# A change to a kernel

A Trainium2 kernel in Tile. Each change is traced through the code before it is run; then its result is given, and at the end why.

## The inputs

From the reference program:

~~~python
D_MODEL = 1024
BATCH = 1
SEQ = 4096
DEPTH = 1
D_MIX = D_MODEL
HEAD_DIM = 64
N_HEADS = 8
N_KV_HEADS = 2
Q_PER_KV = N_HEADS // N_KV_HEADS
D_ATTN = N_HEADS * HEAD_DIM
D_KV = N_KV_HEADS * HEAD_DIM
WINDOW = 128
BLOCK = 128
N_GM_GROUPS = 8
GM_GROUP_DIM = 64
D_GM = N_GM_GROUPS * GM_GROUP_DIM
CHUNK = 128
D_IN = D_ATTN + 2 * D_KV + D_ATTN + 3 * D_GM
EPS = 1e-6
NEG_INF = -1e30
kernel_name = "hymba_style_bidir_attn_gmlp_hybrid"
_first_inputs = setup_inputs
_narrow_inputs = setup_inputs
_drawn_inputs = setup_inputs
def setup_inputs(seed: int = 0) -> dict:
    key = jax.random.key(seed)
    ks = jax.random.split(key, 12)
    f32 = jnp.float32
    x = jax.random.normal(ks[0], (BATCH, SEQ, D_MODEL), f32)
    c = jax.random.normal(ks[1], (BATCH, D_MODEL), f32)
    w_ada = jax.random.normal(ks[2], (DEPTH, D_MODEL, 3 * D_MODEL), f32) * D_MODEL ** -0.5
    b_ada = jax.random.normal(ks[3], (DEPTH, 3 * D_MODEL), f32) * 0.02
    norm_gain = 1.0 + 0.01 * jax.random.normal(ks[4], (DEPTH, D_MODEL), f32)
    w_in = jax.random.normal(ks[5], (DEPTH, D_MODEL, D_IN), f32) * D_MODEL ** -0.5
    q_gain = 1.0 + 0.01 * jax.random.normal(ks[6], (DEPTH, HEAD_DIM), f32)
    k_gain = 1.0 + 0.01 * jax.random.normal(ks[7], (DEPTH, HEAD_DIM), f32)
    sink = jax.random.normal(ks[8], (DEPTH, N_HEADS), f32) * 0.5
    w_s = jax.random.normal(ks[9], (DEPTH, N_GM_GROUPS, CHUNK, CHUNK), f32) * (0.5 * CHUNK ** -0.5)
    b_s = 1.0 + 0.01 * jax.random.normal(ks[10], (DEPTH, N_GM_GROUPS, CHUNK), f32)
    w_out = jax.random.normal(ks[11], (DEPTH, D_MIX, D_MODEL), f32) * D_MIX ** -0.5
    return {"x": x, "c": c, "w_ada": w_ada, "b_ada": b_ada, "norm_gain": norm_gain,
            "w_in": w_in, "q_gain": q_gain, "k_gain": k_gain, "sink": sink,
            "w_s": w_s, "b_s": b_s, "w_out": w_out}
def setup_inputs(seed=0):
    import zlib
    import numpy as np
    out = dict(_first_inputs(seed))
    spreads = {}
    factors = {'norm_gain': 8.0, 'q_gain': 8.0, 'k_gain': 8.0, 'sink': 8.0, 'b_s': 8.0}
    for name, (base, spread) in spreads.items():
        noise = np.random.default_rng([zlib.crc32(name.encode()), seed]).standard_normal(out[name].shape)
        drawn = base * np.exp(spread * noise) if base else spread * noise
        out[name] = __import__('jax').numpy.asarray(drawn.astype(out[name].dtype))
    for name, factor in factors.items():
        out[name] = (out[name] * factor).astype(out[name].dtype)
    return out
def setup_inputs(seed=0):
    out = dict(_narrow_inputs(seed))
    wider = {'norm_gain': 3.51, 'q_gain': 6.61, 'k_gain': 7.17, 'b_s': 6.65}
    for name, times in wider.items():
        mean = out[name].mean()
        out[name] = (mean + times * (out[name] - mean)).astype(out[name].dtype)
    return out
def setup_inputs(seed=0):
    import zlib
    import numpy as np
    out = dict(_drawn_inputs(seed))
    spreads = {}
    factors = {}
    for name, (base, spread) in spreads.items():
        noise = np.random.default_rng([zlib.crc32(name.encode()), seed]).standard_normal(out[name].shape)
        drawn = base * np.exp(spread * noise) if base else spread * noise
        out[name] = __import__('jax').numpy.asarray(drawn.astype(out[name].dtype))
    for name, factor in factors.items():
        out[name] = (out[name] * factor).astype(out[name].dtype)
    return out
~~~

## The kernel

This version passes the check below. Parts that the changes do not touch are left out, as marked.

~~~python
import math
from contextlib import ExitStack
import concourse.bass as bass
import concourse.tile as tile
from concourse import mybir
from concourse.masks import make_identity
F32 = mybir.dt.float32
F32R = mybir.dt.float32r
AF = mybir.ActivationFunctionType
ALU = mybir.AluOpType
AX = mybir.AxisListType
PSUM = bass.MemoryType.PSUM
DRAM = bass.MemoryType.DRAM
P = 128
S = 4096
D = 1024
KC = D // P
NB = S // P
NH = 8
NKV = 2
QPK = NH // NKV
HD = 64
NG = 8
DA = NH * HD
DKV = NKV * HD
DG = NG * HD
C1 = 2 * DA + 2 * DKV
C2 = 3 * DG
EPS = 1e-6
MASKED = -1e34
TUNE = dict(pin0=4, pin1=4, pinx=1, pinb=1, sqb=2, gfb=3, pk=3, pq=0, pg=0, bg0=4, vm=[[], ["v0", "v1", "g0", "g1",
# ... lines 32 to 35 left out
def body(tc, x, xT, c, cT, w_adaT, b_adaT, w_gate, b_gate, ngT, w_in, q_gain, k_gain, sink, wsT, bsT, w_out, out):
    nc = tc.nc
    V, A, G, T = nc.vector, nc.scalar, nc.gpsimd, nc.tensor
    ctx = ExitStack()
    const = ctx.enter_context(tc.tile_pool(name="const", bufs=1))
    dram = ctx.enter_context(tc.tile_pool(name="dram", bufs=1, space=DRAM))
    yT = [[dram.tile([P, 4, P], F32, name=f"yT{b}_{h}") for h in range(2)] for b in range(NB)]
    chained = [False]
    def pe(ins):
        if chained[0]:
            tc.keep_in_program_order(ins)
    def mm(ps, lhsT, rhs, start, stop):
        pe(T.matmul(ps, lhsT, rhs, start=start, stop=stop))
    def tr(ps, src):
        pe(T.transpose(ps, src, ident))
    def flat(t):
        return t.rearrange("p a b -> p (a b)")
    ident = const.tile([P, P], F32, name="ident")
    ones = const.tile([P, P], F32, name="ones")
    mhalf = const.tile([P, 16], F32, name="mhalf")
    rstd = const.tile([P, NB], F32, name="rstd")
    gcol = const.tile([P, KC], F32, name="gcol")
    shift = const.tile([P, KC], F32, name="shift")
    scol = const.tile([P, KC], F32, name="scol")
    scolg = const.tile([P, KC], F32, name="scolg")
    bada = const.tile([P, 2, KC], F32, name="bada")
    ng = const.tile([P, KC], F32, name="ng")
    bias2 = const.tile([P, C2], F32, name="bias2")
    def rsqrt_mean(dst, src, n, width):
        V.tensor_scalar(dst, src, 1.0 / n, EPS, ALU.mult, ALU.add)
        G.tensor_tensor(dst, dst, mhalf[:, :width], ALU.pow)
    def proj_ops(ps, n, xh, xl, wh, wl, c0, first=True, last=True):
        def one(k, j):
            l, r = ((xh, wh), (xh, wl), (xl, wh))[j]
            mm(ps[:, :n], l[k] if isinstance(l, list) else l[:, k], r[k][:, c0 : c0 + n], first and k == 0 and j == 0, last and k == KC - 1 and j == 2)
        return [[(lambda k=k, j=j: one(k, j)) for j in range(3)] for k in range(KC)]
    def split_x(pool, xr, b, eng, bufs=2, pin=False):
        xh = pool.tile([P, KC, P], F32R, tag="xh", name=f"xh{b}", bufs=bufs)
        xl = pool.tile([P, KC, P], F32R, tag="xl", name=f"xl{b}", bufs=bufs)
        A.copy(xh, xr)
        ins = eng.tensor_tensor(xl, xr, xh.bitcast(F32), ALU.subtract)
        if pin:
            tc.keep_in_program_order(ins)
        return xh, xl
    def load_xT(pool, b, bufs=2, tail=False):
        t = pool.tile([P, KC, P], F32, tag="xraw", name=f"xraw{b}" + "v" * tail, bufs=bufs)
        nc.sync.dma_start(t, xT[b])
        return t
    ps_mm, ps_s, ps_t, ps_o = (
        ctx.enter_context(tc.tile_pool(name=f"ps_{t}", bufs=2, space=PSUM)) for t in ("mm", "s", "t", "o")
    )
    turn = [0]
    def bank(kinds, name):
        t = kinds[turn[0] % len(kinds)]
        turn[0] += 1
        pool = {"m": ps_mm, "s": ps_s, "t": ps_t, "o": ps_o}[t]
        return pool.tile([P, 512], F32, tag="mm" if t == "m" else t, name=name)
    p1 = ExitStack()
    base = ctx.enter_context(tc.tile_pool(name="base", bufs=1))
    right = ExitStack()
    wr = right.enter_context(tc.tile_pool(name="w1", bufs=1, side="right"))
    CA = DA + 2 * DKV
    w1h, w1l, wgh, wgl = [], [], [], []
    for k in range(KC):
        w1h.append(wr.tile([P, CA], F32R, name=f"w1h{k}"))
        w1l.append(wr.tile([P, CA], F32R, name=f"w1l{k}"))
    for k in range(KC):
        wgh.append(base.tile([P, DA], F32R, tag=f"h{k}", name=f"wgh{k}"))
        wgl.append(base.tile([P, DA], F32R, tag=f"l{k}", name=f"wgl{k}"))
    bias1 = base.tile([P, C1], F32, tag="bias1", name="bias1")
    ap = base
    cp = p1.enter_context(tc.tile_pool(name="c1", bufs=1))
    negd = cp.tile([P, 3, 3, P], F32, name="negd")
    pow2 = cp.tile([P, NH + NKV], F32, name="pow2")
    kgain = cp.tile([P, HD], F32, name="kgain")
    nsink = cp.tile([P, NH], F32, name="nsink")
    sinkb = cp.tile([P, NH], F32, name="sinkb")
    kT = [[cp.tile([P, 3, P], F32R, name=f"kT{j}_{i}") for i in range(2)] for j in range(NKV)]
# ... lines 114 to 116 left out
    NS = 3
    LAG = 3
    def load1(b):
        d = blk.setdefault(b, {})
        d["xr"] = load_xT(ap, b)
        load_tok(b)
    def load_tok(b, pool=None):
        d = blk[b]
        xt = (pool or ap).tile([P, D], F32, tag="xtok", name=f"xtok{b}", bufs=1)
        ins = nc.sync.dma_start(xt, x[b * P : (b + 1) * P])
        if b >= NS and TUNE["pinx"]:
            tc.keep_in_program_order(ins)
        d["xt"] = xt
    def stats1(b):
        xt = blk[b]["xt"]
        A.activation(xt, xt, AF.Square, accum_out=rstd[:, b : b + 1])
        rsqrt_mean(rstd[:, b : b + 1], rstd[:, b : b + 1], D, 1)
    def split1(b):
        blk[b]["xh"], blk[b]["xl"] = split_x(ap, blk[b]["xr"], b, G, pin=TUNE["pin0"] <= b <= TUNE["pin1"])
    def post(b, n, ps):
        {"k": post_kv, "q": post_q, "g": post_g}[n](b, ps)
    def main1(b, n, ps, done):
        w, wh, wl, c0, cost = {
            "k": (2 * DKV, w1h, w1l, DA, 109),
            "q": (DA, w1h, w1l, 0, 216),
            "g": (DA, wgh, wgl, 0, 216),
        }[n]
        fs = [f for kk in proj_ops(ps, w, blk[b]["xh"], blk[b]["xl"], wh, wl, c0) for f in kk]
        if done:
            last = fs[-1]
            fs[-1] = lambda: (last(), done(b, n, ps))
        return [(cost, f) for f in fs]
    def mains1(i):
        parts = []
        if NS <= i < NB:
            parts = [(i, n) for n in TUNE["order"]]
        if i == NB - 1:
            parts.remove((i, "g"))
        if i == NB:
            parts = [(NB - 1, "g")]
        if i >= NB:
            parts += [(f, "f") for f in TUNE["vm"][i - NB]]
        ops = []
        for b, n in parts:
            if n == "f":
                ops += main_f(b)
            else:
                ps = ps_mm.tile([P, 512], F32, tag="mm", name=f"p{n}{b}")
                ops += main1(b, n, ps, post)
        return ops
    NC = 4
    xs, w2, vfs, gfs = {}, {}, {}, {}
    raws2, n_split, sqs = {}, {"x": 0, "v": 0, "g": 0}, []
    fill = [f for part in TUNE["vm"] for f in part]
    last_use = {int(f[1]): n for n, f in enumerate(fill)}
    def load_v(b):
        if b < NC:
            raws2[b] = load_xT(base, b, tail=True)
    def split_v(b):
        while n_split["x"] < NC and (n_split["x"] < 2 or last_use[n_split["x"] - 2] < b):
            n = n_split["x"]
            xs[n] = split_x(base, raws2[n], f"{n}v", G)
            n_split["x"] += 1
            load_v(n + 2)
    def split_wf(n, upto):
        while n_split[n] < min(upto, KC // 2):
            n_split[n] += 1
            split_w2(n, n_split[n] - 1)
    def evac_v(b, ps):
        vfs[b] = vr.tile([P, NG, HD], F32, tag="vf", name=f"vf{b}", bufs=NC)
        V.scalar_tensor_tensor(flat(vfs[b]), ps, rstd[:, b : b + 1], bias2[:, DG : 2 * DG], ALU.mult, ALU.add)
    def evac_g(b, ps):
        if b < 2:
            gfs[b] = base.tile([P, DG], F32, tag="bgw", name=f"gfm{b}", bufs=2)
        else:
            if b == 2:
                t = base.tile([P, D], F32, tag="xtok", name="gfm23", bufs=1)
                gfs[2], gfs[3] = t[:, :DG], t[:, DG:]
        V.scalar_tensor_tensor(gfs[b], ps, rstd[:, b : b + 1], bias2[:, 2 * DG :], ALU.mult, ALU.add)
    def norm_v(b, sq):
        vf = vfs[b]
        A.activation(sq, vf, AF.Square)
        ss = base.tile([P, NG], F32, tag="ssv", name=f"ssv{b}", bufs=4)
        V.tensor_reduce(ss, sq, axis=AX.X, op=ALU.add)
        rsqrt_mean(ss, ss, HD, NG)
        V.tensor_mul(vf, vf, ss.unsqueeze(2).to_broadcast([P, NG, HD]))
    def fill_norm(b):
        if not sqs:
            sqs.append(base.tile([P, C1], F32, tag="bias1", name="sqs"))
        norm_v(b, sqs[0][:, (b % 2) * DG : (b % 2 + 1) * DG].rearrange("p (g d) -> p g d", g=NG))
    def main_f(f):
        n, b = f[0], int(f[1])
        ps = ps_mm.tile([P, 512], F32, tag="mm", name=f"p{n}2_{b}")
        box = {}
        def start():
            split_v(fill.index(f))
            split_wf(n, KC)
            box["f"] = [q for kk in proj_ops(ps, DG, *xs[b], *w2[n], 0) for q in kk]
        def end():
            if n == "v":
                evac_v(b, ps)
                if TUNE["vn"]:
                    fill_norm(b)
            else:
                evac_g(b, ps)
            split_v(fill.index(f) + 1)
        ops = [(0, start)] + [(216, lambda n=n: box["f"][n]()) for n in range(3 * KC)]
        return ops + [(0, end)]
    with tc.tile_pool(name="start", bufs=1) as st:
        scb = st.tile([P, D], F32, name="scb")
        qgain = st.tile([P, HD], F32, name="qgain")
# ... lines 228 to 232 left out
        G.memset(pow2[:, NH:], 1.0)
        nc.sync.dma_start(scb, c.to_broadcast([P, D]))
        A.activation(scb, scb, AF.Silu)
        nc.sync.dma_start(scolg, cT)
        A.activation(scolg, scolg, AF.Silu)
        nc.sync.dma_start(bada, b_adaT)
        nc.sync.dma_start(ng, ngT)
        V.tensor_scalar_add(bada[:, 1], bada[:, 1], 1.0)
        def ada_col(part, k, dst):
            w = st.tile([P, D], F32, tag="wada", name=f"wada{part}_{k}", bufs=4)
            r0 = part * D + k * P
            nc.sync.dma_start(w, w_adaT[r0 : r0 + P])
            V.tensor_tensor_reduce(w, w, scb, 1.0, 0.0, ALU.mult, ALU.add, dst[:, k : k + 1])
        pss = {}
        for p, t, names in ((ps_mm, "mm", ("pkk",)), (ps_s, "s", ("q0", "q1")), (ps_t, "t", ("g0", "g1")), (ps_o, "o", ("pk2", "q2"))):
            for n in names:
                pss[n] = p.tile([P, 512], F32, tag=t, name=f"start_{n}")
# ... lines 250 to 254 left out
        def start_x(b):
# ... lines 256 to 258 left out
            else:
                xh, xl = [], []
                for i in range(2):
                    t = [base.tile([P, KC // 2, P], (F32, F32R, F32R)[j], tag=("ph", "ph", "pl")[j], name=f"x2{i}{j}", bufs=4)
# ... lines 263 to 270 left out
                proj_ops(pss[b, n], w, blk[b]["xh"], blk[b]["xl"], wh, wl, c0, n != "k" or b != 1, n != "k" or b != 0)
# ... lines 272 to 274 left out
        def masks():
            tmp = st.tile([P, D], F32, tag="xtok", name="tmp", bufs=1)
# ... lines 277 to 290 left out
        def bias_step(k):
            ada_col(0, k, shift)
            sk, (raw, rawg) = shift[:, k : k + 1], raws[k]
            V.tensor_add(sk, sk, bada[:, 0, k : k + 1])
            if k == 0:
                V.tensor_scalar_mul(bias1[:, :CA], raw, sk)
                A.activation(bias1[:, CA:], rawg, AF.Copy, scale=sk)
            else:
                V.scalar_tensor_tensor(bias1[:, :CA], raw, sk, bias1[:, :CA], ALU.mult, ALU.add)
                t = base.tile([P, 2, DA], F32, tag="qT", name=f"tb{k}", bufs=2)[:, 0]
                A.activation(t, rawg, AF.Copy, scale=sk)
                G.tensor_tensor(bias1[:, CA:], bias1[:, CA:], t, ALU.add)
        xr0 = None
        def scale_step(k):
# ... lines 305 to 308 left out
            raw = st.tile([P, CA], F32, tag="raw", name=f"w1raw{k}", bufs=4)
            tag, bufs = ("th", 1) if k % 4 == 3 else ("gf", 3)
            rawg = base.tile([P, DA], F32, tag=tag, name=f"wgraw{k}", bufs=bufs)
# ... lines 312 to 321 left out
        for k in range(KC):
# ... lines 323 to 326 left out
            t = base.tile([P, DA], F32, tag="qf", name=f"tg{k}", bufs=2)
# ... lines 328 to 358 left out
    hq = p1.enter_context(tc.tile_pool(name="q1", bufs=1, reuse_waits="tile"))
    hp = p1.enter_context(tc.tile_pool(name="h1", bufs=2, reuse_waits="tile"))
    def alloc_qk(b):
        d = blk[b]
        if "ss" not in d:
            d["ss"] = hp.tile([P, NH + NKV], F32, tag="ss", name=f"ss{b}")
            d["sq"] = hq.tile([P, NH + NKV, HD], F32, tag="sq", name=f"sq{b}", bufs=TUNE["sqb"])
    def post_kv(b, pk):
# ... lines 367 to 369 left out
        kvf = hq.tile([P, 2, NKV, HD], F32, tag="kvf", name=f"kvf{b}", bufs=2)
# ... lines 371 to 376 left out
        vs = hp.tile([P, NKV, 2, HD], F32R, tag="vs", name=f"vs{b}", bufs=5)
# ... lines 378 to 385 left out
    def post_q(b, pq):
        d = blk[b]
        rs = rstd[:, b : b + 1]
        qf = base.tile([P, NH, HD], F32, tag="qf", name=f"qf{b}", bufs=2)
        V.scalar_tensor_tensor(flat(qf), pq, rs, bias1[:, :DA], ALU.mult, ALU.add)
        d["q"] = qf
        alloc_qk(b)
        A.activation(d["sq"][:, :NH], qf, AF.Square)
        d["done"] = d.get("done", 0) + 1
        if d["done"] == 2:
            norm_qk(b)
    def rnorm(b, c0, c1):
        sq, ss = blk[b]["sq"][:, c0:c1], blk[b]["ss"][:, c0:c1]
        V.tensor_reduce(ss, sq, axis=AX.X, op=ALU.add)
        rsqrt_mean(ss, ss, HD, c1 - c0)
        if c0 == 0:
            V.tensor_mul(ss, ss, pow2[:, c0:c1])
    def norm_qk(b):
        d = blk[b]
        if b >= TUNE["ksplit"]:
            rnorm(b, 0, NH + NKV)
            norm_k(b)
        else:
            rnorm(b, 0, NH)
        norm_q(b)
    def norm_k(b):
        d = blk[b]
        ss, k = d["ss"], d["k"]
        E = G if b < TUNE["pk"] else V
        E.tensor_mul(k, k, ss[:, NH:].unsqueeze(2).to_broadcast([P, NKV, HD]))
        E.tensor_mul(k, k, kgain.unsqueeze(1).to_broadcast([P, NKV, HD]))
    def norm_q(b):
        d = blk[b]
        ss, qf = d["ss"], d["q"]
        E1 = V if TUNE["qeng"] == "V" and b >= TUNE["pq"] else G
        E1.tensor_mul(qf, qf, ss[:, :NH].unsqueeze(2).to_broadcast([P, NH, HD]))
    def post_g(b, pg):
        gf = base.tile([P, DA], F32, tag="gf", name=f"gf{b}", bufs=TUNE["gfb"])
        V.scalar_tensor_tensor(gf, pg, rstd[:, b : b + 1], bias1[:, DA + 2 * DKV :], ALU.mult, ALU.add)
        blk[b]["gf"] = gf
    def tr_k(b):
        pt = ps_t.tile([P, P], F32, tag="t", name=f"pkT{b}")
        tr(pt, flat(blk[b]["k"]))
        for j in range(NKV):
            src = pt[j * HD : (j + 1) * HD]
            hi, lo = (t[:, b % 3] for t in kT[j])
            A.copy(hi[:HD], src)
            A.copy(hi[HD:], src)
            V.tensor_tensor(lo[:HD], src, hi[:HD].bitcast(F32), ALU.subtract)
    def tr_q(b):
        d = blk[b]
        d["qT"] = base.tile([P, NH, P], F32R, tag="qT", name=f"qT{b}", bufs=2)
        qf = flat(d["q"])
        pt = ps_s.tile([P, 4, P], F32, tag="s", name=f"pqT{b}")
        for i in range(4):
            tr(pt[:, i], qf[:, i * P : (i + 1) * P])
        for e in range(2):
            src = pt[e * HD : (e + 1) * HD]
            hi, lo = d["qT"][:HD, e::2], d["qT"][HD:, e::2]
            A.copy(hi, src)
            V.tensor_tensor(lo, src, hi.bitcast(F32), ALU.subtract)
    def slots(b):
        by = {(b + r) % 3: b + r for r in (-1, 0, 1) if 0 <= b + r < NB}
        s = sorted(by)
        assert s[-1] - s[0] + 1 == len(s)
        return by, s[0], s[-1] + 1
    def silu1(bs):
        for b in bs:
            g = blk[b]["gf"]
            t = base.tile([P, DA], F32, tag="th", name=f"th{b}", bufs=1)
            A.activation(t, g, AF.Tanh, scale=0.5)
            if b < TUNE["pg"]:
                G.tensor_scalar(t, t, 1.0, 1.0, ALU.add, ALU.mult)
                G.tensor_tensor(g, g, t, ALU.mult)
            else:
                V.scalar_tensor_tensor(g, t, 1.0, g, ALU.add, ALU.mult)
    def qk(b, h):
        d = blk[b]
        j, i = divmod(h, QPK)
        _, s0, s1 = slots(b)
        if i == 0:
            d["m", j] = hp.tile([P, QPK], F32, tag="mx", name=f"mx{b}_{j}")
            d["pr", j] = []
            d["den", j] = hp.tile([P, QPK], F32, tag="den", name=f"den{b}_{j}")
        m = d["m", j]
        pss = ps_s.tile([P, 3, P], F32, tag="s", name=f"s{b}_{h}")
        for a in range(2):
            mm(pss[:, s0:s1], d["qT"][:, h], kT[j][a][:, s0:s1], a == 0, a == 1)
        t = hp.tile([P, 3, P], F32, tag="pr", name=f"pr{b}_{h}", bufs=8)
# ... lines 475 to 478 left out
        A.activation(t, t, AF.Exp, bias=m[:, i : i + 1], scale=-1.0, accum_out=d["den", j][:, i : i + 1])
        if i == QPK - 1:
            softmax(b, j)
    def softmax(b, j):
        d = blk[b]
        _, s0, s1 = slots(b)
        m = d["m", j]
        den = d["den", j]
        es = hp.tile([P, QPK], F32, tag="es", name=f"es{b}_{j}")
# ... lines 488 to 494 left out
    def pt_(b, j, a):
        d = blk[b]
        pt = ps_t.tile([P, QPK, P], F32, tag="t", name=f"pT{b}_{j}_{a}")
        for i in range(QPK):
            tr(pt[:, i], d["pr", j][i][:, a])
        ph = base.tile([P, QPK, P], F32R, tag="ph", name=f"ph{b}_{j}_{a}", bufs=4)
        pl = base.tile([P, QPK, P], F32R, tag="pl", name=f"pl{b}_{j}_{a}", bufs=4)
        A.copy(ph, pt)
        V.tensor_tensor(pl, pt, ph.bitcast(F32), ALU.subtract)
        d["p", j, a] = ph, pl
    def pv_(b, j, a):
        d = blk[b]
        by, s0, s1 = slots(b)
        if a == s0:
            d["po", j] = ps_o.tile([P, QPK, P], F32, tag="o", name=f"po{b}_{j}")
        po = d["po", j]
        lhs = flat(blk[by[a]]["vs"][:, j])
        ph, pl = d["p", j, a]
        mm(po, lhs, ph, a == s0, False)
        mm(po, lhs, pl, False, a == s1 - 1)
        if a == s1 - 1:
            if j == 0:
                d["y"] = hp.tile([P, 4, P], F32, tag="y", name=f"y{b}")
            lo = hp.tile([HD, QPK, P], F32, tag="lo", name=f"lo{b}_{j}", bufs=1)
# ... lines 519 to 521 left out
    def finish1(b):
        d = blk[b]
        V.tensor_tensor(d["y"], d["y"], d["pg"], ALU.mult)
        (nc.scalar if b == NB - 1 else nc.sync).dma_start(yT[b][0], d["y"])
    def tr_g(b):
        d = blk[b]
        pt = ps_s.tile([P, 4, P], F32, tag="s", name=f"gT{b}")
        for i in range(4):
            tr(pt[:, i], d["gf"][:, i * P : (i + 1) * P])
        d["pg"] = pt
    def bg_bias2(n):
# ... lines 533 to 536 left out
        w = ap.tile([P, 512], F32, tag="bgw", name=f"bgw{n}", bufs=2)
# ... lines 538 to 545 left out
    def end_bias2(t):
        acc = bias2[:, 512 * t : 512 * t + 512]
        pb = ps_t.tile([P, 512], F32, tag="t", name=f"pb2_{t}")
        mm(pb, ones, acc, True, True)
        A.copy(acc, pb)
    def sides1(i):
        s = []
        def add(pos, f):
            s.append((pos, len(s), f))
# ... lines 555 to 566 left out
        if 0 <= a < NB:
# ... lines 568 to 573 left out
            seq = [(j, q) for j in range(NKV) for q in range(s0, s1)]
            for n, (j, q) in enumerate(seq):
                add(TUNE["pt0"] + TUNE["ptd"] * n, lambda j=j, q=q: pt_(a, j, q))
                add(TUNE["pt0"] + TUNE["ptd"] * n + TUNE["pvlag"], lambda j=j, q=q: pv_(a, j, q))
            add(TUNE["trg"], lambda: tr_g(a))
            add(max(TUNE["fin"], TUNE["pt0"] + TUNE["ptd"] * 5 + TUNE["pvlag"] + 0.001), lambda: finish1(a))
        if i == NB - 1:
            add(0.3, load_w2)
            add(0.31, load_w2)
            add(0.4, lambda: load_v(0))
            add(0.41, lambda: load_v(1))
        if i == NB:
            add(TUNE["vx"], lambda: split_v(0))
            for m in range(KC // 2):
                add(TUNE["wv0"] + TUNE["wvd"] * m, lambda m=m: split_wf("v", m + 1))
        for m in range(KC // 2):
            pos = TUNE["wg0"] + TUNE["wgd"] * m
            if i == NB + int(pos):
                add(pos % 1, lambda m=m: split_wf("g", m + 1))
        if i <= NB:
            add(TUNE["trk"], lambda: tr_k(i - 1))
            add(TUNE["trq"], lambda: tr_q(i - 1))
        return sorted(s, key=lambda t: t[:2])
    def run_iter(i):
        side = sides1(i)
        ops = mains1(i)
        total = sum(cst for cst, _ in ops)
        t = 0
        for cst, f in ops:
            while side and side[0][0] * total <= t:
                side.pop(0)[2]()
            f()
            t += cst
        for _, _, f in side:
            f()
    def end_bias1(c0, w):
        pb = ps_mm.tile([P, 512], F32, tag="mm", name=f"pb1_{c0}")
        mm(pb[:, :w], ones, bias1[:, c0 : c0 + w], True, True)
        A.copy(bias1[:, c0 : c0 + w], pb[:, :w])
    post(0, "k", pss[0, "k"])
    post(1, "k", pss[1, "k"])
# ... lines 615 to 617 left out
    pss[2, "g"] = ps_mm.tile([P, 512], F32, tag="mm", name="pg2")
    for kk in proj_ops(pss[2, "g"], DA, blk[2]["xh"], blk[2]["xl"], wgh, wgl, 0):
        for f in kk:
            f()
    for n, b in TUNE["sb"]:
# ... lines 623 to 627 left out
    for b in range(2):
        tr_k(b)
        tr_q(b)
    vr = None
    c2 = {"u": 0, "v": DG, "g": 2 * DG}
    def halves(name):
        out = []
        for i, t in enumerate(("qf", "qf", "gf", "th", "qT", "qT", "gf", "ph", "pl", "ph", "pl", "ph", "pl", "ph")):
            n = {"qf": 2, "gf": 3, "th": 1, "qT": 2, "ph": 4, "pl": 4}[t]
            if t == "qT":
                q = base.tile([P, 2, 512], F32R, tag=t, name=f"{name}{i}", bufs=n)
                out += [q[:, 0], q[:, 1]]
            else:
                out.append(base.tile([P, 512], F32R, tag=t, name=f"{name}{i}", bufs=n))
        return out
    def alloc_w2(pool, n):
        if n == "u":
            ts = halves("w2u")
            w2[n] = ts[::2], ts[1::2]
        else:
            w2[n] = [[pool.tile([P, DG], F32R, tag=f"{t}{k}", name=f"w2{n}{t}{k}") for k in range(KC)] for t in "hl"]
    pending = [(n, k2) for n in "vgu" for k2 in range(KC // 2)]
    loaded = {}
    def load_w2():
        if not pending:
            return
        n, k2 = pending.pop(0)
        c0 = C1 + c2[n]
        name = f"w2raw{n}{k2}"
        if (n, k2) == ("v", 1):
            raw = []
            for j in range(2):
                raw.append(base.tile([P, DG], F32, tag="bgw", name=f"{name}_{j}", bufs=2))
                nc.sync.dma_start(raw[j], w_in[(2 * k2 + j) * P : (2 * k2 + j + 1) * P, c0 : c0 + DG])
        else:
            if (n, k2) == ("v", 0):
                t = base.tile([P, D], F32, tag="xtok", name=name, bufs=1).rearrange("p (k c) -> p k c", k=2)
            else:
                t = vr.tile([P, 2, DG], F32, tag="raw2", name=name, bufs=3)
            raw = [t[:, j] for j in range(2)]
            src = w_in[2 * k2 * P : (2 * k2 + 2) * P, c0 : c0 + DG]
            nc.sync.dma_start(t, src.rearrange("(k p) c -> p k c", p=P))
        loaded[n, k2] = raw
    def split_w2(n, k2):
        raw = loaded.pop((n, k2))
        for j in range(2):
            k = 2 * k2 + j
            gk = gcol[:, k : k + 1]
            h, l = w2[n][0][k], w2[n][1][k]
            r = raw[j]
            if j == 0:
                V.tensor_scalar_mul(h, r, gk)
                V.scalar_tensor_tensor(l, r, gk, h.bitcast(F32), ALU.mult, ALU.subtract)
            else:
                G.tensor_scalar(r, r, gk, 1.0, ALU.mult, ALU.mult)
                A.copy(h, r)
                G.tensor_tensor(l, r, h.bitcast(F32), ALU.subtract)
        load_w2()
    for i in range(NS, NB + LAG):
        chained[0] = TUNE["ch0"] < i < NB + TUNE["unch"]
        run_iter(i)
        if i == NB - 1:
            right.close()
            vr = right.enter_context(tc.tile_pool(name="w2v", bufs=1, side="right", reuse_waits="tile"))
            alloc_w2(vr, "v")
            alloc_w2(base, "g")
            for _ in range(3):
                load_w2()
    chained[0] = False
    p1.close()
    p2 = ExitStack()
    alloc_w2(base, "u")
    hp = p2.enter_context(tc.tile_pool(name="h2", bufs=2, reuse_waits="tile"))
    ybuf = [base.tile([P, 512], F32, tag="gf", name="ybuf0", bufs=3), base.tile([P, 512], F32, tag="pl", name="ybuf1", bufs=4)]
    ybuf.append(hp.tile([P, 512], F32, name="ybuf2", bufs=1))
    gate = None
    nx = [0]
    def split2(b):
        nx[0] += 1
        xs[b] = split_x(base, load_xT(base, b), b, V if nx[0] < 3 else G)
    def proj2(b, n):
        ps = bank("mo" if b >= NC else "m", f"p{n}2_{b}")
        for kk in proj_ops(ps, DG, *xs[b], *w2[n], 0):
            for f in kk:
                f()
        return ps
    def hl_v(b, vh, vl):
        c = b % NC
        vf = vfs.pop(b)
        A.copy(vh[:, :, c], vf)
        V.tensor_tensor(vl[:, :, c], vf, vh[:, :, c].bitcast(F32), ALU.subtract)
    def gmlp_v(b, vh, vl):
        evac_v(b, proj2(b, "v"))
        sq = base.tile([P, D], F32, tag="xtok", name=f"sqv{b}", bufs=1)
        norm_v(b, sq[:, :DG].rearrange("p (g d) -> p g d", g=NG))
        hl_v(b, vh, vl)
    def gmlp_u(b, ug):
        c = b % NC
        pu = proj2(b, "u")
        V.scalar_tensor_tensor(ug[:, c], pu, rstd[:, b : b + 1], bias2[:, :DG], ALU.mult, ALU.add)
        V.tensor_mul(ug[:, c], ug[:, c], gfs.pop(b))
    def gmlp_gu(b, ug):
        pg = proj2(b, "g")
        gf = base.tile([P, DG], F32, tag="bgw", name=f"gfm{b}", bufs=2)
        V.scalar_tensor_tensor(gf, pg, rstd[:, b : b + 1], bias2[:, 2 * DG :], ALU.mult, ALU.add)
        A.activation(gf, gf, AF.Silu)
        gfs[b] = gf
        gmlp_u(b, ug)
    def gmlp_mix(b0, vh, vl, ug):
        for g2 in range(NG // 2):
            ps = ps_s.tile([P, 2, NC * HD], F32, tag="s", name=f"sv{b0}_{g2}")
            for gi in range(2):
                g = 2 * g2 + gi
                for i, (l, r) in enumerate(((wsh, vh), (wsh, vl), (wsl, vh))):
                    mm(ps[:, gi], l[:, g], flat(r[:, g]), i == 0, i == 2)
            for gi in range(2):
                g = 2 * g2 + gi
                dst = ug[:, :, g * HD : (g + 1) * HD]
                V.scalar_tensor_tensor(dst, ps[:, gi].rearrange("p (c e) -> p c e", c=NC), bs[:, g : g + 1], dst,
                                       ALU.add, ALU.mult)
        for c in range(NC):
            pt = ps_t.tile([P, 4, P], F32, tag="t", name=f"yT{b0}_{c}")
            for i in range(4):
                tr(pt[:, i], ug[:, c, i * P : (i + 1) * P])
            y = ybuf[(b0 + c) % 3]
            A.copy(y, flat(pt))
            nc.scalar.dma_start(yT[b0 + c][1], y.rearrange("p (a b) -> p a b", a=4))
    def bg_gate(k):
        nonlocal gate
        if k == 0:
            gate = base.tile([P, C1], F32, tag="bias1", name="gate")[:, :D]
        w = vr.tile([P, D], F32, tag="raw2", name=f"wg{k}", bufs=3)
        nc.sync.dma_start(w, w_gate[k * P : (k + 1) * P])
        if k == 0:
            V.tensor_scalar_mul(gate, w, scolg[:, 0:1])
        else:
            V.scalar_tensor_tensor(gate, w, scolg[:, k : k + 1], gate, ALU.mult, ALU.add)
    def end_gate():
        w = vr.tile([P, D], F32, tag="raw2", name="bgate", bufs=3)
        nc.sync.dma_start(w, b_gate.to_broadcast([P, D]))
        for i in range(2):
            cs = slice(i * 512, (i + 1) * 512)
            ps = ps_t.tile([P, 512], F32, tag="t", name=f"gps{i}")
            mm(ps, ones, gate[:, cs], True, True)
            V.tensor_tensor(gate[:, cs], ps, w[:, cs], ALU.add)
    woraw, woh2 = {}, []
    wo = [None] * KC
    def load_wo(k):
        woraw[k] = vr.tile([P, D], F32, tag="raw2", name=f"woraw{k}", bufs=3)
        nc.sync.dma_start(woraw[k], w_out[k * P : (k + 1) * P])
        (V if k < 6 else G).tensor_mul(woraw[k], woraw[k], gate)
    def split_wo(k):
        raw = woraw[k]
        if k < KC // 2:
            wo[k] = [[base.tile([P, 512], F32R, tag=f"{t}{2 * k + i}", name=f"wo{t}{k}_{i}") for i in range(2)] for t in "hl"]
        else:
            if not woh2:
                woh2.extend(halves("wo"))
            t = woh2[4 * k - 16 : 4 * k - 12]
            wo[k] = [t[:2], t[2:]]
        for i in range(2):
            r = raw[:, i * 512 : (i + 1) * 512]
            h, l = wo[k][0][i], wo[k][1][i]
            A.copy(h, r)
            V.tensor_tensor(l, r, h.bitcast(F32), ALU.subtract)
    wsh = hp.tile([P, NG, P], F32R, name="wsh", bufs=1)
    wsl = hp.tile([P, NG, P], F32R, name="wsl", bufs=1)
    bs = hp.tile([P, NG], F32, name="bs", bufs=1)
    for b0 in range(0, NB, NC):
        vh = hp.tile([P, NG, NC, HD], F32R, tag="vh", name=f"vh{b0}", bufs=1)
        vl = hp.tile([P, NG, NC, HD], F32R, tag="vl", name=f"vl{b0}", bufs=1)
        ug = hp.tile([P, NC, DG], F32, tag="ug", name=f"ug{b0}", bufs=2)
        if b0 == 0:
            for m in range(KC // 2):
                split_w2("u", m)
            for b in range(NC):
                A.activation(gfs[b], gfs[b], AF.Silu)
            for b in range(NC):
                if not TUNE["vn"]:
                    fill_norm(b)
                hl_v(b, vh, vl)
            wsr = vr.tile([P, D], F32, tag="raw2", name="wsr", bufs=3)
            wsr3 = wsr.rearrange("p (g t) -> p g t", g=NG)
            nc.sync.dma_start(wsr3, wsT)
            nc.sync.dma_start(bs, bsT)
            A.copy(wsh, wsr3)
            G.tensor_tensor(wsl, wsr3, wsh.bitcast(F32), ALU.subtract)
            steps = [("u", b) for b in (2, 3, 0, 1)]
        else:
            steps = [(n, b) for b in range(b0, b0 + NC) for n in "vg"]
        steps.append(("v", b0 + NC))
        for (n, b), (_, nb) in zip(steps[:-1], steps[1:]):
            if nb != b and nb < NB and (n, b) != ("u", 2):
                split2(nb)
            if n == "v":
                gmlp_v(b, vh, vl)
                continue
# ... lines 825 to 832 left out
            if NB - 2 <= b:
                load_wo(b - (NB - 2))
        gmlp_mix(b0, vh, vl, ug)
    p2.close()
    p3 = ExitStack()
    hp = p3.enter_context(tc.tile_pool(name="h3", bufs=1, reuse_waits="tile"))
    xp = p3.enter_context(tc.tile_pool(name="x3", bufs=4, reuse_waits="tile"))
    ld = {}
    def y_tile(b, dt, tag, name):
        pool, bufs = (base, 2) if b % 3 < 2 else (hp, 1)
        return pool.tile([P, KC, P], dt, tag=tag, name=f"{name}{b}", bufs=bufs)
    def load3(b):
        yr = y_tile(b, F32, "xraw", "yr")
        for h in range(2):
            nc.sync.dma_start(yr[:, 4 * h : 4 * h + 4], yT[b][h])
        xt = xp.tile([P, D], F32, tag="xt3", name=f"xt3_{b}")
        nc.sync.dma_start(xt, x[b * P : (b + 1) * P])
        ld[b] = yr, xt
    def split3(b):
        yr, _ = ld[b]
        yh, yl = y_tile(b, F32R, "xh", "yh"), y_tile(b, F32R, "xl", "yl")
        A.copy(yh, yr)
        V.tensor_tensor(yl, yr, yh.bitcast(F32), ALU.subtract)
        return yh, yl
    woh = [[None] * KC for _ in range(2)]
    wol = [[None] * KC for _ in range(2)]
    def out_block(b, group, i):
        _, xt = ld[b]
        V.tensor_tensor(xt[:, i * 512 : (i + 1) * 512], group, xt[:, i * 512 : (i + 1) * 512], ALU.add)
        nc.sync.dma_start(out[b * P : (b + 1) * P, i * 512 : (i + 1) * 512], xt[:, i * 512 : (i + 1) * 512])
    NF = 1
    first = []
    for b in range(NF):
        load3(b)
    for k in range(KC):
        split_wo(k)
        if k + 2 < KC:
            load_wo(k + 2)
        for i in range(2):
            woh[i][k], wol[i][k] = wo[k][0][i], wo[k][1][i]
        if k == 0:
            for b in range(NF):
                yh, yl = split3(b)
                for i in range(2):
                    ps = bank("most", f"po3_{b}_{i}")
                    first.append((b, i, ps, proj_ops(ps, 512, yh, yl, woh[i], wol[i], 0)))
        for _, _, _, g in first:
            for f in g[k]:
                f()
    for b, i, ps, _ in first:
        out_block(b, ps, i)
    for b in range(NF, NB):
        load3(b)
        yh, yl = split3(b)
        for i in range(2):
            ps = bank("most", f"po3_{b}_{i}")
            for kk in proj_ops(ps, 512, yh, yl, woh[i], wol[i], 0):
                for f in kk:
                    f()
            out_block(b, ps, i)
    p3.close()
    right.close()
    ctx.close()
def kernel(x, c, w_ada, b_ada, norm_gain, w_in, q_gain, k_gain, sink, w_s, b_s, w_out):
# ... lines 897 to 899 left out
    def cols(a, n):
        return np.ascontiguousarray(np.asarray(a).reshape(n, KC, P).transpose(2, 0, 1))
    x = np.asarray(x).reshape(S, D)
    w_ada = np.asarray(w_ada).reshape(D, 3 * D)
    b_ada = np.asarray(b_ada).reshape(3, D)
    arrays = {
        "x": np.ascontiguousarray(x),
        "xT": np.ascontiguousarray(x.reshape(NB, P, KC, P).transpose(0, 3, 2, 1)),
        "c": np.ascontiguousarray(np.asarray(c).reshape(1, D)),
        "cT": cols(c, 1).reshape(P, KC),
# ... lines 910 to 913 left out
        "ngT": cols(norm_gain, 1).reshape(P, KC),
        "w_in": np.ascontiguousarray(np.asarray(w_in).reshape(D, C1 + C2)),
        "q_gain": np.ascontiguousarray(np.asarray(q_gain).reshape(1, HD)),
        "k_gain": np.ascontiguousarray(np.asarray(k_gain).reshape(1, HD)),
        "sink": np.ascontiguousarray(np.asarray(sink).reshape(1, NH)),
        "wsT": np.ascontiguousarray(np.asarray(w_s).reshape(NG, P, P).transpose(2, 0, 1)),
        "bsT": np.ascontiguousarray(np.asarray(b_s).reshape(NG, P).T),
        "w_out": np.ascontiguousarray(np.asarray(w_out).reshape(D, D)),
    }
    nc = bacc.Bacc("TRN2", target_bir_lowering=False, num_devices=1)
    args = [
        nc.dram_tensor(n, a.shape, mybir.dt.from_np(a.dtype), kind="ExternalInput").ap() for n, a in arrays.items()
    ]
    args.append(nc.dram_tensor("out", (S, D), F32, kind="ExternalOutput").ap())
    with tile.TileContext(nc) as tc:
        body(tc, *args)
    r = run_bass_kernel_spmd(nc, [arrays], core_ids=[0])
    return r.results[0]["out"].reshape(1, S, D)
~~~

## The check

Each version is built for the chip and then run in the instruction-level simulator with its race detector on. The run must end, and the outputs must be finite and agree with the reference within bounds. A version can fail by a data race, a semaphore race, a deadlock, NaN or inf, wrong values, a read of memory that it has not written, or a refusal by the build. The simulator fills memory that was never written with NaN and refuses most reads of bytes that still belong to an earlier tile. Tile gives a tile its slot at its first write; tiles of one tag take their slots in the order in which the code first writes them, while other ready work may be reordered; a deadlock over slots is found when the kernel is built. The race detector takes semaphore waits and drains, with what follows from them, as order. Queue order serves between TensorE's matmuls and transposes, except in the row-tile case below; on another engine it does not order a compute instruction's write after an earlier compute instruction's read, whatever the distance. It also counts as data races, when nothing orders them, two engines on one PSUM bank and 32-partition quadrant, reads included; two matmuls from different row tiles of one tiling mode into one bank and quadrant; and two Pool instructions in which different Q7 cores both read or both write the same 16 partitions, the cores being counted from each operand's start partition. A wait on an engine's compute instruction covers its earlier compute instructions. Most reads of SBUF or PSUM bytes last written under another tensor's name are refused, padding included.

## Change 1, to the kernel above

~~~diff
--- before.py
+++ after.py
@@ -40,6 +40,7 @@
     const = ctx.enter_context(tc.tile_pool(name="const", bufs=1))
     dram = ctx.enter_context(tc.tile_pool(name="dram", bufs=1, space=DRAM))
     yT = [[dram.tile([P, 4, P], F32, name=f"yT{b}_{h}") for h in range(2)] for b in range(NB)]
+    wB = {m: dram.tile([P, KC // 2, 512], F32, name=f"wB_{m}") for m in ("B11", "T2", "T3", "T1", "B21", "B22", "T4")}
     chained = [False]
     def pe(ins):
         if chained[0]:
@@ -770,26 +771,146 @@
             ps = ps_t.tile([P, 512], F32, tag="t", name=f"gps{i}")
             mm(ps, ones, gate[:, cs], True, True)
             V.tensor_tensor(gate[:, cs], ps, w[:, cs], ALU.add)
-    woraw, woh2 = {}, []
-    wo = [None] * KC
-    def load_wo(k):
-        woraw[k] = vr.tile([P, D], F32, tag="raw2", name=f"woraw{k}", bufs=3)
-        nc.sync.dma_start(woraw[k], w_out[k * P : (k + 1) * P])
-        (V if k < 6 else G).tensor_mul(woraw[k], woraw[k], gate)
-    def split_wo(k):
-        raw = woraw[k]
-        if k < KC // 2:
-            wo[k] = [[base.tile([P, 512], F32R, tag=f"{t}{2 * k + i}", name=f"wo{t}{k}_{i}") for i in range(2)] for t in "hl"]
-        else:
-            if not woh2:
-                woh2.extend(halves("wo"))
-            t = woh2[4 * k - 16 : 4 * k - 12]
-            wo[k] = [t[:2], t[2:]]
+    chunk = {}
+    def wo_rows(k):
+        chunk["r"] = []
+        for kk in (k, k + KC // 2):
+            t = vr.tile([P, D], F32, tag="raw2", name=f"woraw{kk}", bufs=3)
+            nc.sync.dma_start(t, w_out[kk * P : (kk + 1) * P])
+            V.tensor_mul(t, t, gate)
+            chunk["r"].append(t)
+    def wo_sums(k):
+        ra, rb = chunk["r"]
+        t = vr.tile([P, D], F32, tag="raw2", name=f"wosum{k}", bufs=3)
+        b11, b12, b21, b22 = ra[:, :512], ra[:, 512:], rb[:, :512], rb[:, 512:]
+        t1, t2 = t[:, :512], t[:, 512:]
+        V.tensor_tensor(t1, b12, b11, ALU.subtract)
+        V.tensor_tensor(t2, b22, t1, ALU.subtract)
+        V.tensor_tensor(b12, b22, b12, ALU.subtract)
+        for m, src in (("B11", b11), ("T1", t1), ("T2", t2), ("T3", b12), ("B21", b21), ("B22", b22)):
+            nc.sync.dma_start(wB[m][:, k], src)
+        chunk["t4"] = (b21, t2)
+    def wo_last(k):
+        b21, t2 = chunk["t4"]
+        V.tensor_tensor(b21, b21, t2, ALU.subtract)
+        nc.sync.dma_start(wB["T4"][:, k], b21)
+    SUMS = ("S1", "S2", "S3", "S4")
+    ORDER = (("A11", "B11", "X"), ("S2", "T2", "Y"), ("S3", "T3", "Z"), ("S1", "T1", "Y"), ("A12", "B21", "X"),
+             ("S4", "B22", "Y"), ("A22", "T4", "Z"))
+    NP = NB // 2
+    wts, staged, raw3, opnd, sums3, xt3, banks, part = {}, {}, {}, {}, {}, {}, {}, {}
+    def stage_w(m, i, pool, tag, bufs):
+        t = pool.tile([P, 2, 512], F32, tag=tag, name=f"st{m}_{i}", bufs=bufs)
+        nc.sync.dma_start(t, wB[m][:, 2 * i : 2 * i + 2])
+        staged[m, i] = t
+    def split_wm(m, i, eng=None):
+        t = staged.pop((m, i))
+        for j in range(2):
+            h, l = (wts[m][a][2 * i + j] for a in range(2))
+            A.copy(h, t[:, j])
+            (eng or V).tensor_tensor(l, t[:, j], h.bitcast(F32), ALU.subtract)
+    def load3(p):
         for i in range(2):
-            r = raw[:, i * 512 : (i + 1) * 512]
-            h, l = wo[k][0][i], wo[k][1][i]
-            A.copy(h, r)
-            V.tensor_tensor(l, r, h.bitcast(F32), ALU.subtract)
+            for h in range(2):
+                nc.sync.dma_start(raw3[p % 2][i][:, 4 * h : 4 * h + 4], yT[2 * p + i][h])
+    def load_x3(p):
+        for i in range(2):
+            b = 2 * p + i
+            nc.sync.dma_start(xt3[p % 2][i], x[b * P : (b + 1) * P])
+    def quarters(p):
+        r = raw3[p % 2]
+        return {f"A{i + 1}{h + 1}": flat(r[i][:, 4 * h : 4 * h + 4]) for i in range(2) for h in range(2)}
+    def sum3(p, names):
+        q = quarters(p) | sums3
+        for n in names:
+            a, b, op = {"S1": ("A21", "A22", ALU.add), "S2": ("S1", "A11", ALU.subtract),
+                        "S3": ("A11", "A21", ALU.subtract), "S4": ("A12", "S2", ALU.subtract)}[n]
+            G.tensor_tensor(sums3[n], q[a], q[b], op)
+    def prep3(p, i):
+        n = ORDER[i][0]
+        src = (quarters(p) | sums3)[n]
+        h, l = opnd[n]
+        A.copy(flat(h), src)
+        V.tensor_tensor(flat(l), src, flat(h).bitcast(F32), ALU.subtract)
+    def prod3(p, i):
+        n, m, z = ORDER[i]
+        if i == 0:
+            banks.update(
+                (z, pool.tile([P, 512], F32, tag=t, name=f"o{z}{p}")) for z, pool, t in (("X", ps_mm, "mm"), ("Y", ps_o, "o"), ("Z", ps_s, "s"))
+            )
+        ps, (xh, xl), (wh, wl) = banks[z], opnd[n], wts[m]
+        for k in range(KC // 2):
+            for j, (l, r) in enumerate(((xh, wh), (xh, wl), (xl, wh))):
+                pe(T.matmul(ps, l[:, k], r[k], start=i < 3 and k == 0 and j == 0, stop=k == KC // 2 - 1 and j == 2,
+                            skip_group_check=i >= 3))
+    def post3(p, i):
+        p1, u2, u4 = part["p1"], part["u2"], ybuf[0]
+        if i == 0:
+            A.copy(p1, banks["X"])
+        if i == 1:
+            V.tensor_tensor(u2, banks["Y"], p1, ALU.add)
+        if i == 3:
+            V.tensor_tensor(u4, banks["Y"], p1, ALU.add)
+    def out3(p, i):
+        (x11, x12), (x21, x22) = ((t[:, :512], t[:, 512:]) for t in xt3[p % 2])
+        z = None
+        if i == 0:
+            G.tensor_tensor(x12, x12, part["p1"], ALU.add)
+        if i == 1:
+            G.tensor_tensor(x21, x21, part["u2"], ALU.add)
+        if i == 3:
+            G.tensor_tensor(x22, x22, ybuf[0], ALU.add)
+            z, dst, b, h = "Z", x22, 1, 1
+        if i == 4:
+            z, dst, b, h = "X", x11, 0, 0
+        if i == 5:
+            z, dst, b, h = "Y", x12, 0, 1
+        if i == 6:
+            z, dst, b, h = "Z", x21, 1, 0
+        if z:
+            V.tensor_tensor(dst, banks[z], dst, ALU.add)
+            r0 = (2 * p + b) * P
+            nc.sync.dma_start(out[r0 : r0 + P, h * 512 : (h + 1) * 512], dst)
+    def w_tiles(ts):
+        return ts[:4], ts[4:]
+    def before_last():
+        t = {n: [vr.tile([P, 512], F32R, tag=f"{n}{k}", name=f"wo3{n}{k}") for k in range(KC)] for n in "hl"}
+        wts["B11"], wts["T2"] = (t["h"][:4], t["l"][:4]), (t["h"][4:], t["l"][4:])
+        raw3[0] = [base.tile([P, KC, P], F32, tag="xraw", name=f"yr{i}", bufs=2) for i in range(2)]
+        load3(0)
+        for m, i in (("B11", 0), ("B11", 1), ("T2", 0)):
+            stage_w(m, i, vr, "raw2", 3)
+        g = base.tile([P, C1], F32, tag="bias1", name="s12")
+        sums3["S1"], sums3["S2"] = g[:, :512], g[:, 512:1024]
+        o = base.tile([P, 2, 4, P], F32R, tag="xtok", name="oA11", bufs=1)
+        opnd["A11"] = o[:, 0], o[:, 1]
+        opnd["S2"] = [vr.tile([P, 4, P], F32R, tag="vf", name=f"oS2{a}", bufs=NC) for a in "hl"]
+        part["p1"], part["u2"] = (vr.tile([P, 512], F32, tag="vf", name=n, bufs=NC) for n in ("p1", "u2"))
+    def before_last2():
+        split_wm("B11", 0)
+        split_wm("B11", 1)
+        sum3(0, ("S1", "S2"))
+        prep3(0, 0)
+        stage_w("T2", 1, vr, "raw2", 3)
+        split_wm("T2", 0)
+        split_wm("T2", 1)
+        prep3(0, 1)
+    def behind_last():
+        sums3.update((n, base.tile([P, 512], F32, tag="bgw", name=n, bufs=2)) for n in ("S3", "S4"))
+        sum3(0, ("S3", "S4"))
+        for i, m in enumerate(("T3", "T1")):
+            wts[m] = [[base.tile([P, 512], F32R, tag=f"{t}{4 * i + k}", name=f"wo{m}{t}{k}") for k in range(4)] for t in "hl"]
+        xx = [base.tile([P, 2, 4, P], F32R, tag=t, name=f"o{t}{i}", bufs=2) for t in ("xh", "xl") for i in range(2)]
+        for n, o in zip(("S3", "S1", "A12", "S4"), xx):
+            opnd[n] = o[:, 0], o[:, 1]
+        for i in range(2):
+            stage_w("T3", i, vr, "raw2", 3)
+            split_wm("T3", i)
+        prep3(0, 2)
+        prod3(0, 0)
+        post3(0, 0)
+        prod3(0, 1)
+        post3(0, 1)
     wsh = hp.tile([P, NG, P], F32R, name="wsh", bufs=1)
     wsl = hp.tile([P, NG, P], F32R, name="wsl", bufs=1)
     bs = hp.tile([P, NG], F32, name="bs", bufs=1)
@@ -815,12 +936,16 @@
             steps = [("u", b) for b in (2, 3, 0, 1)]
         else:
             steps = [(n, b) for b in range(b0, b0 + NC) for n in "vg"]
+            if b0 + NC == NB:
+                steps[5], steps[6] = steps[6], steps[5]
         steps.append(("v", b0 + NC))
         for (n, b), (_, nb) in zip(steps[:-1], steps[1:]):
-            if nb != b and nb < NB and (n, b) != ("u", 2):
+            if nb != b and nb < NB and (n, b) != ("u", 2) and (nb < NC or nb not in xs):
                 split2(nb)
             if n == "v":
                 gmlp_v(b, vh, vl)
+                if b == NB - 1:
+                    before_last()
                 continue
             if n == "u":
                 gmlp_u(b, ug)
@@ -830,66 +955,67 @@
                 bg_gate(b - 8)
             if b == 17:
                 end_gate()
-            if NB - 2 <= b:
-                load_wo(b - (NB - 2))
+            if 18 <= b < 30:
+                (wo_rows, wo_sums, wo_last)[b % 3]((b - 18) // 3)
+            if b == NB - 2:
+                before_last2()
+        if b0 + NC == NB:
+            behind_last()
         gmlp_mix(b0, vh, vl, ug)
     p2.close()
     p3 = ExitStack()
     hp = p3.enter_context(tc.tile_pool(name="h3", bufs=1, reuse_waits="tile"))
-    xp = p3.enter_context(tc.tile_pool(name="x3", bufs=4, reuse_waits="tile"))
-    ld = {}
-    def y_tile(b, dt, tag, name):
-        pool, bufs = (base, 2) if b % 3 < 2 else (hp, 1)
-        return pool.tile([P, KC, P], dt, tag=tag, name=f"{name}{b}", bufs=bufs)
-    def load3(b):
-        yr = y_tile(b, F32, "xraw", "yr")
-        for h in range(2):
-            nc.sync.dma_start(yr[:, 4 * h : 4 * h + 4], yT[b][h])
-        xt = xp.tile([P, D], F32, tag="xt3", name=f"xt3_{b}")
-        nc.sync.dma_start(xt, x[b * P : (b + 1) * P])
-        ld[b] = yr, xt
-    def split3(b):
-        yr, _ = ld[b]
-        yh, yl = y_tile(b, F32R, "xh", "yh"), y_tile(b, F32R, "xl", "yl")
-        A.copy(yh, yr)
-        V.tensor_tensor(yl, yr, yh.bitcast(F32), ALU.subtract)
-        return yh, yl
-    woh = [[None] * KC for _ in range(2)]
-    wol = [[None] * KC for _ in range(2)]
-    def out_block(b, group, i):
-        _, xt = ld[b]
-        V.tensor_tensor(xt[:, i * 512 : (i + 1) * 512], group, xt[:, i * 512 : (i + 1) * 512], ALU.add)
-        nc.sync.dma_start(out[b * P : (b + 1) * P, i * 512 : (i + 1) * 512], xt[:, i * 512 : (i + 1) * 512])
-    NF = 1
-    first = []
-    for b in range(NF):
-        load3(b)
-    for k in range(KC):
-        split_wo(k)
-        if k + 2 < KC:
-            load_wo(k + 2)
+    raw3[1] = [hp.tile([P, KC, P], F32, name=f"yr3_{i}") for i in range(2)]
+    for q in range(2):
+        xt3[q] = [hp.tile([P, D], F32, name=f"xt3_{q}{i}") for i in range(2)]
+    o = hp.tile([P, 2, 4, P], F32R, name="oA22")
+    opnd["A22"] = o[:, 0], o[:, 1]
+    hv = halves("wo")
+    wts["B21"], wts["B22"] = w_tiles(hv[:8]), w_tiles(hv[8:])
+    late = ("T1", "B21", "B22", "T4")
+    stages = [(m, i) for m in late for i in range(2)]
+    for m, i in stages[:3]:
+        stage_w(m, i, hp, "stage", 3)
+    load_x3(0)
+    load3(1)
+    pend = stages[3:]
+    def ready(m):
         for i in range(2):
-            woh[i][k], wol[i][k] = wo[k][0][i], wo[k][1][i]
-        if k == 0:
-            for b in range(NF):
-                yh, yl = split3(b)
-                for i in range(2):
-                    ps = bank("most", f"po3_{b}_{i}")
-                    first.append((b, i, ps, proj_ops(ps, 512, yh, yl, woh[i], wol[i], 0)))
-        for _, _, _, g in first:
-            for f in g[k]:
-                f()
-    for b, i, ps, _ in first:
-        out_block(b, ps, i)
-    for b in range(NF, NB):
-        load3(b)
-        yh, yl = split3(b)
-        for i in range(2):
-            ps = bank("most", f"po3_{b}_{i}")
-            for kk in proj_ops(ps, 512, yh, yl, woh[i], wol[i], 0):
-                for f in kk:
-                    f()
-            out_block(b, ps, i)
+            split_wm(m, i, (V, G)[i])
+            if pend:
+                stage_w(*pend.pop(0), hp, "stage", 3)
+    r2 = [vr.tile([P, 2, 512], F32R, tag="raw2", name=f"woT4_{i}", bufs=3) for i in range(3)]
+    wts["T4"] = w_tiles([t[:, j] for t in r2 for j in range(2)]
+                        + [base.tile([P, 512], F32R, tag="pl", name="woT4_6", bufs=4), hp.tile([P, 512], F32R, name="woT4_7")])
+    prep3(0, 3)
+    ready("T1")
+    prep3(0, 4)
+    out3(0, 0)
+    out3(0, 1)
+    for p in range(NP):
+        if p:
+            if p + 1 < NP:
+                load_x3(p + 1)
+                sum3(p + 1, SUMS)
+        for i in range(7):
+            if p or i > 1:
+                prod3(p, i)
+                post3(p, i)
+                out3(p, i)
+            if i == 3 and p + 2 < NP:
+                load3(p + 2)
+            if p == 0:
+                if 1 <= i < 4:
+                    ready(late[i])
+                if 1 <= i < 3:
+                    prep3(0, i + 4)
+                if i == 2:
+                    load_x3(1)
+                    sum3(1, SUMS)
+                for q in {3: (0, 1, 2), 4: (3, 4), 5: (5,), 6: (6,)}.get(i, ()):
+                    prep3(1, q)
+            elif p + 1 < NP:
+                prep3(p + 1, i)
     p3.close()
     right.close()
     ctx.close()
~~~

### Trace

**Step 1. Hunks in order.**
- Hunk 1: seven DRAM tiles `wB_*` of `[P, 4, 512]` in pool `dram`.
- Hunk 2: removes `load_wo`/`split_wo`. Adds `wo_rows`/`wo_sums`/`wo_last` (tag `raw2`, 3 slots), staging, operand preparation, seven products over three banks X (`mm`), Y (`o`), Z (`s`), and `before_last`, `before_last2`, `behind_last`, which reuse tags `h*`, `l*`, `vf`, `xraw`, `xtok`, `bias1`, `bgw`, `xh`, `xl`.
- Hunk 3: swaps steps 5 and 6 in the last group, and guards `split2`.
- Hunk 4: schedules the weight work at blocks 18 to 29. Pool `h3` and the output loop are rebuilt over 16 block pairs.

**Step 2. Is the algebra right?** The weight sums are T1 = B12−B11, T2 = B22−T1 and T3 = B22−B12; the stored T4 is B21−T2. Left sums: S1 = A21+A22, S2 = S1−A11, S3 = A11−A21, S4 = A12−S2.
- C11 = X after i=4 = A11·B11 + A12·B21. Right.
- C12 = p1 + Y after i=5 = P1 + S2T2 + S1T1 + S4B22. Right.
- C22 = u4 (p1 + S2T2 + S1T1) plus Z at i=3, which is S3T3. Right.
- C21 = u2 (p1 + S2T2) plus Z after i=6, S3T3 + A22(B21−T2). The usual sign is −A22(T2−B21), so it agrees.

A's K halves match: `yT[2p+i][h]` fills chunks 4h to 4h+3, and `wo_rows` pairs rows k and k+4.

**Step 3. Do the in-place weight sums destroy anything early?** `b12` becomes T3 after t1 has read it. `b21` becomes T4 only in `wo_last`, after B21's DMA was issued; that write-after-read is on one tile, so Tile waits for the DMA. `t2` is still live in `t`.

Trips: b=18,19,20 give k=0; b=27,28,29 give k=3. `gate` is finished at b=17. Three `raw2` tiles are live at once, in three slots. The next `wo_rows` needs two slots, whose releases depend only on DMAs and Vector operations already issued. No cycle follows.

**Step 4. Swapped steps.** The final list is v28 g28 v29 g29 v30 v31 g30 g31. `split2(31)` precedes v30. At (v31, g30), `nb`=30 is in `xs`, so nothing is split; likewise at (g30, g31). Thus `xh`/`xl` hold exactly 30 and 31. With `b0`=0, `nb < NC` keeps the old calls. `before_last` follows v31 and `before_last2` follows g30.

**Step 5. Are reused slots dead?** After v31:
- `vr` tags `h*`, `l*` (v weights) are finished; B11 and T2 take them.
- `vf`: oS2h, oS2l, p1, u2 fill four slots, and vf28 to vf31 were consumed by `hl_v`.
- `xtok`: sqv31 was last read by `norm_v`.
- `bias1`: `gate` was last read at b=27.
- `xraw`: 30 and 31 were already split, and `yT[0]`, `yT[1]` were stored long before.

After g31: base `h*`, `l*` (g weights), `bgw` and `xh`/`xl` are free. First writes go S3 then S1 in `xh`, A12 then S4 in `xl`, S3 then S4 in `bgw`. Nothing later asks for these tags.

**Step 6. `ybuf[0]` stays live as u4: does `halves("wo")` starve tag `gf`?** There are three slots: two w2u tiles plus ybuf0. `halves` wants two, which are those of w2u, dead after g31. Tag `pl`: three in `halves` plus `woT4_6` make four; ybuf1 is dead after the last mix. `ph` 4, `qf` 2, `qT` 2 and `th` 1 match. `halves` yields 12+4 = 16 pieces, eight each for B21 and B22. T4 takes six from `raw2`, plus `woT4_6` and `woT4_7`: eight. This closes.

**Step 7. Space.** h2 held ybuf2 2048 + wsh/wsl 8192 + bs 32 + vh/vl 16384 + ug 16384 = 43040 bytes per partition. h3 holds yr3 8192 + xt3 16384 + oA22 4096 + stage 12288 + woT4_7 2048 = 43008. It fits in what `p2.close()` gives back, with 32 bytes spare.

**Step 8. Staging.** `stages[:3]` = T1_0, T1_1, B21_0. `ready("T1")` stages B21_1 and B22_0; `ready("B21")` at i=1 stages B22_1 and T4_0; `ready("B22")` at i=2 stages T4_1; `ready("T4")` at i=3 finds both. Each `staged.pop` has its entry. Use comes later: T1 at i=3, B21 at 4, B22 at 5, T4 at 6. T3 was split in `behind_last`.

**Step 9. Operands for p=0, 1, middle, last.** For p=0, prep 0 to 2 come before the mix, 3 and 4 before the loop, 5 at i=1, 6 at i=2. `sum3(1, SUMS)` at i=2 comes after prep 5 read S4. `load3(2)` at i=3 rewrites `raw3[0]` after prep 6. Preparation for p=1 is 0,1,2 at i=3, 3,4 at i=4, then 5 and 6, each issued behind the product that read the old operand.

At p=7, `sum3(8)` reads `raw3[0]`, loaded at p=6; the sums of 7 were consumed during p=6. `load3(9)` rewrites `raw3[1]`, whose preparation ended in p=6. `load_x3(8)` follows the output DMAs of pair 6. p=15 prepares nothing. Pairs 14 and 15 read yT 28 to 31, already written.

**Step 10. PSUM accumulation.** Can `start=False` at i≥3 lose a partial sum? The Trainium skill's PSUM page says a matmul without `first_mm` adds where the written bit is set, that engine reads leave the bits alone, and that a synchronised mid-group read is allowed. X, Y and Z have separate 2 KiB banks, each cleared once by i=0, 1, 2. The i=3 read of Z ends before i=6 writes it, because Tile serializes engines on one bank. `skip_group_check` covers the reopened groups.

oZ0 is created before the mix's `sv28_*` but first written at i=2, behind them, so it takes a slot after them. X and Y of p=0 hold one slot of `mm` and `o`; the mix uses only `s` and `t`.

**Step 11. Engine legality.** Pool operations read and write SBUF only (p1, u2, ybuf, sums, splits), always from partition 0, so cores keep their own partitions. Vector operations have at most one PSUM input. Matmul operands are F32R, `[128,128]` by `[128,512]`. Every cross-engine order is on Tile's tiles, DRAM tiles included, as each `wB` part is written by b=29 and staged after v31.

**Step 12. Accuracy.** Winograd's form adds cancellation among the quarters, but each product keeps the high/low split with three terms, accumulating in fp32. The extra error is a small factor over rounding near 1e-6. The bounds are not printed, which leaves some doubt.

**Step 13. Weighing.** No fault was followed to a failure. The riskiest access is the reopened accumulation into X, Y and Z after reads, closed by `start=i < 3 and k == 0 and j == 0` with one bank per sum. The tight h3 space closes at 43008 against 43040. Remaining risk lies in numerical bounds and slot ordering; the forecast is a pass.

Verdict before the run: it passes the check (chance of passing: 77 in 100).

### Result

The version passed the check. It also gave the right result on a Trainium2 chip.

## Why change 1 passed

A near version deadlocked:

~~~text
DeadlockException: Deadlock detected!
Tile xh2v_9497 (needed by I-9499, InstTensorCopy from kernel.py::76) is waiting for a slot of tag 'xh' of pool 'base' (bufs=2); all of that tag's slots are held by xh0v_9098, xh1v_9104.
Tile xraw4_10002 (needed by I-10003, InstDMACopy from kernel.py::83) is waiting for a slot of tag 'xraw' of pool 'base' (bufs=2); all of that tag's slots are held by xraw2v_9102, xraw3v_9108.
Tile gate_10654 (needed by I-10657, InstTensorScalarPtr from kernel.py::763) is waiting for a slot of tag 'bias1' of pool 'base' (bufs=1); all of that tag's slots are held by sqs_9883.
[cut]
~~~

From that version to this one:

~~~diff
--- before.py
+++ after.py
@@ -941,5 +941,5 @@
         steps.append(("v", b0 + NC))
         for (n, b), (_, nb) in zip(steps[:-1], steps[1:]):
-            if nb != b and nb < NB and (n, b) != ("u", 2) and nb not in xs:
+            if nb != b and nb < NB and (n, b) != ("u", 2) and (nb < NC or nb not in xs):
                 split2(nb)
             if n == "v":
~~~

The easiest break was the new guard on `split2`. The swap makes `steps[5], steps[6]` run v30 v31 g30 g31, so the guard must keep blocks 30 and 31 from being split twice. But `xs` also still holds entries 0 to 3, set by `split_v` for the earlier v and g products. In group `b0 == 0` the steps are u2, u3, u0, u1, v4. `nb < NC` still calls `split2(0)` and `split2(1)`, making fresh tiles.

The near version's bare `nb not in xs` is false for 0 and 1, so both calls vanish and `gmlp_u` of blocks 0 and 1 reads the old xh0v and xh1v. Tag `xh` has two slots, and xh2v, written earlier in the code, needs one of them. The message says exactly that: xh2v waits while xh0v and xh1v hold both. Their last readers, u0 and u1, stand behind u2, which needs xh2v. The xraw4 line (xraw2v and xraw3v unsplit) and the gate line (`sqs` held) are likely consequences.

The deciding rule comes from the code and the message: a slot is freed only after its tile's last reader, so a reader that must wait for a later tile of a full tag, with no other slot of that tag able to come free, closes a cycle. This version passed in the simulator and, separately, on the chip.

The trace in hindsight. Step 4 decided it: "With `b0`=0, `nb < NC` keeps the old calls" is the protecting fact, though the step does not say that entries 0 and 1 of `xs` point at tiles whose two slots blocks 2 and 3 need. Step 13 names the reopened PSUM accumulation as the riskiest access instead.

The recounts hold: h2 43040 and h3 43008 bytes, 16 pieces from `halves`, five parts still to be staged in `pend`.

The pass settles the doubts on bounds and slot order for this run. Step 12's error size near 1e-6 was an estimate, not printed. The block dispatch in step 4 rests partly on left-out lines around `bg_gate`.

To carry over. When a guard skips remaking a tile because a dictionary already has its key, check that the stored tile's slot has not been claimed by a later tile of the same tag written before the new read.
